# A change to a kernel

A Trainium2 kernel in raw Bass. Each change is traced through the code before it is run; then its result is given, and at the end why.

## The inputs

From the reference program:

~~~python
D_MODEL = 1024
BATCH = 1
SEQ = 2048
DEPTH = 1
D_MIX = D_MODEL
D_GLA = D_MIX // 2
D_CONV = D_MIX - D_GLA
GLA_HEADS = 4
GLA_DV = D_GLA // GLA_HEADS
GLA_DK = GLA_DV // 2
GLA_DQK = GLA_HEADS * GLA_DK
GLA_LOWRANK = 16
GATE_NORMALIZER = 16.0
CHUNK = 64
CONF_KERNEL = 31
CONF_GROUPS = 4
FFN_HIDDEN = 2816
FFN_KERNEL = 3
N_MOD = 6
EPS = 1e-6
SPLITS = (GLA_DQK, 2 * GLA_DQK, 2 * GLA_DQK + D_GLA, 2 * GLA_DQK + 2 * D_GLA,
          2 * GLA_DQK + 2 * D_GLA + GLA_LOWRANK)
IN_COLS = 2 * GLA_DQK + 2 * D_GLA + GLA_LOWRANK + 2 * D_CONV
kernel_name = "hymba_gla_conformer_convffn_adaln"
_drawn_inputs = setup_inputs
def setup_inputs(seed: int = 0) -> dict:
    key = jax.random.key(seed)
    ks = jax.random.split(key, 22)
    def nrm(k, shape, scale):
        return jax.random.normal(k, shape, jnp.float32) * scale
    F2 = 2 * FFN_HIDDEN
    return {
        "x": nrm(ks[0], (BATCH, SEQ, D_MODEL), 1.0),
        "c": nrm(ks[1], (BATCH, D_MODEL), 1.0),
        "ada_w": nrm(ks[2], (DEPTH, D_MODEL, N_MOD * D_MODEL), D_MODEL ** -0.5),
        "ada_b": nrm(ks[3], (DEPTH, N_MOD * D_MODEL), 0.02),
        "norm1_g": 1.0 + nrm(ks[4], (DEPTH, D_MODEL), 0.02),
        "w_in": nrm(ks[5], (DEPTH, D_MODEL, IN_COLS), D_MODEL ** -0.5),
        "w_alpha": nrm(ks[6], (DEPTH, GLA_LOWRANK, GLA_DQK), GLA_LOWRANK ** -0.5),
        "b_alpha": nrm(ks[7], (DEPTH, GLA_DQK), 0.1),
        "gla_norm_g": 1.0 + nrm(ks[8], (DEPTH, GLA_DV), 0.02),
        "conf_dw_w": nrm(ks[9], (DEPTH, CONF_KERNEL, D_CONV), CONF_KERNEL ** -0.5),
        "conf_dw_b": nrm(ks[10], (DEPTH, D_CONV), 0.02),
        "conf_gn_g": 1.0 + nrm(ks[11], (DEPTH, D_CONV), 0.02),
        "conf_gn_b": nrm(ks[12], (DEPTH, D_CONV), 0.02),
        "conf_pw_w": nrm(ks[13], (DEPTH, D_CONV, D_CONV), D_CONV ** -0.5),
        "conf_pw_b": nrm(ks[14], (DEPTH, D_CONV), 0.02),
        "w_out": nrm(ks[15], (DEPTH, D_MIX, D_MODEL), D_MIX ** -0.5),
        "norm2_g": 1.0 + nrm(ks[16], (DEPTH, D_MODEL), 0.02),
        "w_up": nrm(ks[17], (DEPTH, D_MODEL, F2), D_MODEL ** -0.5),
        "ffn_dw_w": nrm(ks[18], (DEPTH, FFN_KERNEL, F2), FFN_KERNEL ** -0.5),
        "ffn_dw_b": nrm(ks[19], (DEPTH, F2), 0.02),
        "w_down": nrm(ks[20], (DEPTH, FFN_HIDDEN, D_MODEL), FFN_HIDDEN ** -0.5),
        "final_g": 1.0 + nrm(ks[21], (D_MODEL,), 0.02),
    }
def setup_inputs(seed=0):
    import zlib
    import numpy as np
    out = dict(_drawn_inputs(seed))
    spreads = {}
    factors = {'norm1_g': 3.88,
     'gla_norm_g': 7.395,
     'conf_dw_b': 27.143,
     'conf_gn_g': 64.0,
     'conf_gn_b': 64.0,
     'conf_pw_b': 57.264,
     'norm2_g': 13.232,
     'ffn_dw_b': 14.087,
     'final_g': 7.694}
    for name, (base, spread) in spreads.items():
        noise = np.random.default_rng([zlib.crc32(name.encode()), seed]).standard_normal(out[name].shape)
        drawn = base * np.exp(spread * noise) if base else spread * noise
        out[name] = __import__('jax').numpy.asarray(drawn.astype(out[name].dtype))
    for name, factor in factors.items():
        out[name] = (out[name] * factor).astype(out[name].dtype)
    return out
~~~

## The kernel

This version passes the check below. Parts that the changes do not touch are left out, as marked.

~~~python
from contextlib import ExitStack
import concourse.bass as bass
from concourse import mybir
F32 = mybir.dt.float32
F32R = mybir.dt.float32r
U8 = mybir.dt.uint8
ALU = mybir.AluOpType
ACT = mybir.ActivationFunctionType
P = 128
SEQ, D = 2048, 1024
KD = D // P
HALF = 1024
NHALF = SEQ // HALF
TT = HALF // P
NB = HALF // 512
CHUNK = 64
NCH = HALF // CHUNK
HEADS, DK, DV = 4, 64, 128
LOWRANK = 16
# ... lines 20 to 33 left out
S_U = 1
S_QK = 9
S_V = 13
S_G = 17
S_PW = 21
S_OUT = 25
S_FFN = 33
NSLAB = S_FFN + 3 * HT
PER = dict(
    raw_in0=16 * NSLAB // 3, raw_in1=16 * NSLAB // 3, raw_in2=16 * NSLAB // 3,
# ... lines 44 to 50 stand in the diff
    v_tr=4, v_ready=4, qk_in=4,
    sc_zero=1, sckt_done=TT, sckt_read=TT, kv_done=TT, state_ready=2 * TT, o_done=TT,
    o_sq=8, o_scaled=8, o_ss=4, o_ln=2, o_rstd=4, o_gated=4,
    cent_done=4, cent_sq=4, cent_out=4, var_done=4, gn_ln=4, gn_rstd=4, gn_done=4, gn_silu=4, pwin_hi=4, pwin_lo=4,
# ... lines 55 to 61 left out
def build(nc, x, c, ada_w, ada_b, norm1_g, w_in, w_alpha, b_alpha, gla_norm_g, conf_dw_w, conf_dw_b,
          conf_gn_g, conf_gn_b, conf_pw_w, conf_pw_b, w_out, norm2_g, w_up, ffn_dw_w, ffn_dw_b, w_down,
          final_g, out):
    with ExitStack() as ctx:
        def sb(name, shape, dt=F32):
            return ctx.enter_context(nc.sbuf_tensor(name, shape, dt))
        sem = {n: ctx.enter_context(nc.semaphore(n)) for n in PER}
        once = {n: ctx.enter_context(nc.semaphore(n)) for n in (
            "vec_in", "ident_zero", "ident_ready", "mask_one", "mask_tri", "mask_ready", "ones_set", "center_ready",
            "consts_set", "vec_tr", "vec_ready", "c_in", "c_silu", "mod_acc", "mod_sum", "mod_ready", "scale_ready",
            "alpha_in", "ada_in0", "ada_in1", "ada_in2")}
        def at(name, h, k, passed=0):
            const = h * PER[name] + k + CREDIT.get(name, 0)
            return sem[name], passed + const if const else passed
        arena_at = -(-nc.sbuf_base // 32) * 32
        arena = sb("arena", [P, 15650])
        act_hi = sb("act_hi", [P, KD, HALF], F32R)
        act_lo = sb("act_lo", [P, KD, HALF], F32R)
        resid = sb("resid", [P, TT, D])
# ... lines 81 to 85 left out
        ones = sb("ones", [P, P])
# ... lines 87 to 91 left out
        mod = sb("mod", [P, 6 * KD])
        scale1 = sb("scale1", [P, KD])
        scale2 = sb("scale2", [P, KD])
        alpha = sb("alpha", [LOWRANK, 256])
        c_col = sb("c_col", [P, KD])
        stat = sb("stat", [P, 2 * TT])
# ... lines 98 to 102 left out
        c_act = sb("c_act", [P, KD])
        def view(at_, n):
            return arena[:, at_:at_ + n]
        q_in = view(0, 2048).rearrange("p (a t) -> p a t", a=2)
# ... lines 107 to 110 left out
        conv_buf = [view(10240 + i * USLOT, USLOT) for i in range(5)]
        scanmask = q_st[:, 2, :]
        a_lr = q_st[:, 0, :]
        cum = resid[:, 4:6, :]
        v_tok = resid[:, 0:4, :].rearrange("p a b -> p (a b)").rearrange("p (t c) -> p t c", t=TT)
        gate = resid[:, 4:8, :]
        def over(name, at_):
            return nc.alloc_sbuf_tensor_at(name, [P, 2, HALF], F32R, offset=arena_at + 4 * at_)
        pwin_hi = [over("pwin_hi0", 4096), over("pwin_hi1", 8192)]
        pwin_lo = [over("pwin_lo0", 6144), over("pwin_lo1", 0)]
        UB = 1026
        s_at = 4 * UB + 3072
        xhat = [view(t * D if t < 6 else s_at + 4096 + (t - 6) * D, D) for t in range(TT)]
        final_row = view(s_at + 4096 + 2048, D)
        u_buf = [[view((2 * b + i) * UB, UB) for i in range(2)] for b in range(2)]
        c_buf = [view(4 * UB + i * 1024, 1024) for i in range(2)]
        gt2_row = view(4 * UB + 2048, 1024)
# ... lines 128 to 137 left out
        ps = [ctx.enter_context(nc.psum_tensor(f"ps{i}", [P, 1024], F32)) for i in range(4)]
# ... lines 139 to 144 left out
        def slab_src(s):
            if s >= S_OUT:
                w, col = w_out2, (s - S_OUT) * P
            elif s >= S_PW:
                w, col = pw2, (s - S_PW) * P
            elif s >= S_QK:
                w, col = w_in2, (s - S_QK) * P
            elif s >= S_U:
                i = (s - S_U) // 2
                w, col = w_in2, (COL_UVAL if (s - S_U) % 2 else COL_UGATE) + i * P
# ... lines 155 to 159 left out
        ADA_N = 256
        ADA_1, ADA_ALL = 2 * D // ADA_N, 6 * D // ADA_N
        def ada_buf(n):
            if n < ADA_1:
                buf = view((6144, 8192, 13320)[n % 3], 2048)
            else:
                t = (0, 2, 6)[n % 3]
# ... lines 167 to 182 stand in the diff
        @block.sync
        def _(sp):
            sp.dma_start(c_col[:, :], c.rearrange("o (p k) -> (o p) k", p=P)).then_inc(once["c_in"], 16)
            ada_v = ada2.rearrange("(p k) n -> p k n", p=P)
            def load_ada(n):
                if n >= 3:
                    sp.wait_ge(once["mod_acc"], KD * (n - 2))
                sp.dma_start(ada_buf(n), ada_v[:, :, n * ADA_N:(n + 1) * ADA_N]).then_inc(once[f"ada_in{n % 3}"], 16)
            for n in range(3):
                load_ada(n)
            sp.dma_start(vec_rows(0)[0:8, :], rows(norm1_g)).then_inc(once["vec_in"], 16)
            sp.dma_start(vec_rows(0)[8:16, :], rows(norm2_g)).then_inc(once["vec_in"], 16)
            sp.dma_start(vec_rows(0)[16:64, :], rows(ada_b)).then_inc(once["vec_in"], 16)
            sp.dma_start(vec_rows(0)[64:65, :], gla_norm_g).then_inc(once["vec_in"], 16)
            sp.dma_start(vec_rows(0)[65:67, :], rows(b_alpha)).then_inc(once["vec_in"], 16)
            for n, v in enumerate((conf_dw_b, conf_gn_g, conf_gn_b, conf_pw_b)):
                sp.dma_start(vec_rows(0)[67 + 4 * n:71 + 4 * n, :], rows(v)).then_inc(once["vec_in"], 16)
            sp.dma_start(vec_rows(0)[83:127, :], rows(ffn_dw_b)).then_inc(once["vec_in"], 16)
            sp.dma_start(vec_rows(1)[0:124, :], conf_dw_w[0].rearrange("k (a p) -> (k a) p", p=P)).then_inc(once["vec_in"], 16)
            ffn_rows = ffn_dw_w[0].rearrange("k (a p) -> (k a) p", p=P)
            sp.dma_start(vec_rows(2)[0:88, :], ffn_rows[0:88, :]).then_inc(once["vec_in"], 16)
            sp.dma_start(vec_rows(3)[0:44, :], ffn_rows[88:132, :]).then_inc(once["vec_in"], 16)
            sp.dma_start(alpha[:, :], w_alpha[0]).then_inc(once["alpha_in"], 16)
            for n in range(3, ADA_1):
                load_ada(n)
            def load(h, s, slot, src, k=0, n=1024):
                sp.wait_ge(*at("split_done", h, s - 2, k))
                dst = raw[slot][:, 0:n]
                if len(src.shape) == 3:
                    dst = dst.rearrange("p (k n) -> p k n", n=P)
                sp.dma_start(dst, src).then_inc(sem[f"raw_in{slot}"], 16)
            up_v = w_up2.rearrange("(k p) n -> p k n", p=P)
            for h in range(NHALF):
                for s in range(S_FFN):
                    load(h, s, s % 3, slab_src(s), n=512 if S_PW <= s < S_OUT else 1024)
                    if h == 0 and 2 <= s < 10:
                        for i in range(2):
                            load_ada(ADA_1 + 2 * (s - 2) + i)
# ... lines 221 to 227 left out
                up(0, S_FFN, 0)
                with sp.Fori(0, NG // 2) as gg:
                    for b in range(2):
# ... lines 231 to 237 stand in the diff
        def _(pool):
            pool.sem_inc(sem["split_done"], CREDIT["split_done"])
            nc.gpsimd.memset(ident[:, :], 0.0).then_inc(once["ident_zero"], 1)
# ... lines 241 to 252 left out
            def split(h, s, k, kr, n=1024, down=None, downs=0):
                slot = s % 3
                pool.wait_ge(*at(f"raw_in{slot}", h, 16 * (s // 3 + 1), kr * 16))
                r = raw[slot][:, 0:n]
                if down is not None:
                    nc.gpsimd.tensor_tensor(r, r, gt2_row, ALU.mult).then_inc(sem["down_scaled"], 1)
                    pool.wait_ge(*at("down_scaled", h, down + 1, downs))
                pool.wait_ge(*at("slab_done", h, s - 2, k))
                pool.sem_inc(sem["slot_taken"], 1)
                nc.gpsimd.tensor_scalar(w_hi[slot][:, 0:n], r, 1.0, 0.0, ALU.mult, ALU.add).then_inc(sem["split_hi"], 1)
# ... lines 263 to 284 stand in the diff
                        s0 = S_FFN + 4 + 6 * b
                        for i in range(4):
                            split(h, s0 + i, gg * 12, gg * 4)
                        for i in range(4, 6):
                            split(h, s0 + i, gg * 12, gg * 4, down=2 * b + i - 4, downs=gg * 4)
                for i in range(2):
                    split(h, NSLAB - 2 + i, 0, 0, down=HT - 2 + i)
# ... lines 292 to 294 left out
        def _(pe):
            for n in ("slab_done", "y_tr", "down_done"):
                pe.sem_inc(sem[n], CREDIT[n])
            mm = nc.tensor.matmul
            pe.wait_ge(once["vec_in"], 13 * 16)
            pe.wait_ge(once["ident_ready"], 1)
            for n, r in enumerate((127, 124, 88, 44)):
                last = nc.tensor.transpose(ps[3][:, n * P:n * P + r], vec_rows(n)[0:r, :], ident[0:r, 0:r])
            last.then_inc(once["vec_tr"], 1)
            def mod_sum(first, last):
                for n in range(first, last):
# ... lines 306 to 312 stand in the diff
            def norm_transposes(h, w, blk):
# ... lines 314 to 320 stand in the diff
                    for t in range(4):
                        last = nc.tensor.transpose(dst[:, t * P:(t + 1) * P],
                                                   xhat[4 * blk + t][:, k * P:(k + 1) * P], ident[:, :])
                    last.then_inc(sem["norm_tr"], 1)
            def act_in(k):
                return act_hi[:, k, :], act_lo[:, k, :]
            def pw_in(k):
                return pwin_hi[k // 2][:, k % 2, :], pwin_lo[k // 2][:, k % 2, :]
            def project(dst, slot, K, src=act_in, ready=(), between=None):
                wh = w_hi[slot][:, :].rearrange("p (k n) -> p k n", n=P)
                wl = w_lo[slot][:, :].rearrange("p (k n) -> p k n", n=P)
                for nb in range(NB):
                    if nb and between is not None:
                        between()
                    cols = slice(nb * 512, nb * 512 + 512)
                    for k in range(K):
                        if (nb, k) in ready:
                            pe.wait_ge(*ready[nb, k])
                        hi, lo = src(k)
                        mm(dst[:, cols], wh[:, k, :], hi[:, cols], start=(k == 0), stop=False)
                        mm(dst[:, cols], wh[:, k, :], lo[:, cols], start=False, stop=False)
                        last = mm(dst[:, cols], wl[:, k, :], hi[:, cols], start=False, stop=(k == K - 1))
                last.then_inc(sem["slab_done"], 1)
            def slab(h, s, ready=(), between=None):
# ... lines 345 to 351 stand in the diff
                for t in range(TT):
                    last = nc.tensor.transpose(dst[:, t * P:(t + 1) * P], src[:, t * P:(t + 1) * P], ident[:, :])
                last.then_inc(sem[done], 1)
# ... lines 355 to 367 left out
            def scores(h, tt):
# ... lines 369 to 371 left out
                for head in range(HEADS):
                    hp, hd = head // 2, head % 2
                    d = slice(64 * hd, 64 * hd + 64)
                    mm(ps[2][:, hd * 512 + hp * P:hd * 512 + hp * P + P], k_in[d, hp, tok], q_in[d, hp, tok],
                       start=True, stop=True)
                for hp in range(2):
                    last = nc.tensor.transpose(ps[2][:, (2 + hp) * P:(3 + hp) * P], k_out[:, hp, tok], ident[:, :])
                last.then_inc(sem["sckt_done"], 1)
            def keys_values(h, tt):
# ... lines 381 to 383 left out
                for par in range(2):
                    t = slice(64 * par, 64 * par + 64)
                    for head in range(HEADS):
                        hp, hd = head // 2, head % 2
                        last = mm(ps[3][64 * hd:64 * hd + 64, par * 512 + hp * P:par * 512 + hp * P + P],
                                  k_out[t, hp, tt * P + 64 * hd:tt * P + 64 * hd + 64], v_tok[t, tt, head * DV:(head + 1) * DV],
                                  start=True, stop=True)
                last.then_inc(sem["kv_done"], 1)
            def outputs(h, tt):
# ... lines 393 to 395 left out
                for hp in range(2):
                    at_ = tt % 4 * 2 * P
                    dst = ps[hp][:, at_:at_ + 2 * P].rearrange("p (d q) -> p d q", d=2)
                    for hd in range(2):
                        head = 2 * hp + hd
                        mm(dst[:, hd, :], v_tok[:, tt, head * DV:(head + 1) * DV], sc_sb[tt % 2][:, hd, hp, :],
                           start=(hd == 0), stop=False)
                    for ch in (2 * tt, 2 * tt + 1):
                        st = state0 if ch == 0 else state[:, ch % 4]
                        last = mm(dst[:, :, ch % 2 * CHUNK:(ch % 2 + 1) * CHUNK], st[:, hp, :],
                                  q_st[:, 2 * hp:2 * hp + 2, ch * CHUNK:(ch + 1) * CHUNK], start=False, stop=(ch % 2 == 1))
                last.then_inc(sem["o_done"], 1)
            def over_partitions(dst, weights, src, done):
                for nb in range(NB):
                    cols = slice(nb * 512, nb * 512 + 512)
                    last = mm(dst[:, cols], weights[:, :], src[:, cols], start=True, stop=True)
                last.then_inc(sem[done], 1)
# ... lines 413 to 421 left out
            def variance(h, i):
                pe.wait_ge(*at("cent_sq", h, i + 1))
                if i < 2:
                    pe.wait_ge(*at("cent_out", h, i + 1))
                else:
                    pe.wait_ge(*at("o_scaled", h, 8))
                over_partitions(ps[i % 2 + (2 if i < 2 else 0)], ones, t_buf[i % 2], "var_done")
            def o_squares(h, head):
# ... lines 430 to 434 left out
                over_partitions(ps[2 + head % 2], ones, (q_in if head < 2 else k_in)[:, head % 2, :], "o_ss")
            def normed_ready(h, w):
                return {(nb, k): at("h_lo", h, w * 16 + 8 * nb + k + 1) for nb in range(NB) for k in range(KD)}
            def up(h, s, k, ht, b, ready=(), between=None):
                for i in range(2):
                    pe.wait_ge(*at("split_done", h, s + i + 1, k))
                    pe.wait_ge(*at("pfree0" if i else "pfree1", h, (17 if i else 16) + b, ht))
                    project(ps[0 if i else 1], (s + i) % 3, KD, ready=() if i else ready,
                            between=None if i else between)
            def down(h, s, k, par, g, g0):
                pe.wait_ge(*at("split_done", h, s + 2, k))
                pe.wait_ge(*at("s_lo", h, 2 * g0 + 2, g * 2))
                for tt in range(TT):
                    pe.wait_ge(*at("down_added", h, g0 * TT + tt - 1, g * TT))
                    tok = slice(tt * P, (tt + 1) * P)
                    for nb in range(2):
                        dst = ps[2 + tt % 2][:, nb * 512:(nb + 1) * 512]
                        cols = slice(nb * 512, (nb + 1) * 512)
                        for b in range(2):
                            wh, wl = w_hi[(s + b) % 3], w_lo[(s + b) % 3]
                            mm(dst, s_hi[par][:, b, tok], wh[:, cols], start=(b == 0), stop=False)
                            mm(dst, s_hi[par][:, b, tok], wl[:, cols], start=False, stop=False)
                            last = mm(dst, s_lo[par][:, b, tok], wh[:, cols], start=False, stop=(b == 1))
                            if (tt, nb, b) == (TT - 1, 1, 0):
                                last.then_inc(sem["slab_done"], 1)
                    last.then_inc(sem["down_done"], 1)
                pe.wait_ge(*at("down_done", h, g0 * TT + TT, g * TT))
                pe.sem_inc(sem["slab_done"], 1)
            for h in range(NHALF):
# ... lines 464 to 466 left out
                slab(h, S_A, ready=normed_ready(h, 0), between=lambda: norm_transposes(h, 0, 1))
                slab(h, S_U)
                pe.wait_ge(once["alpha_in"], 16)
                pe.wait_ge(*at("pfree0", h, 1))
                for a in range(2):
                    for nb in range(NB):
                        cols = slice(nb * 512, nb * 512 + 512)
                        last = mm(ps[2 + a][:, cols], alpha[:, a * P:(a + 1) * P], a_lr[0:LOWRANK, cols],
                                  start=True, stop=True)
# ... lines 476 to 484 stand in the diff
                        centered(h, 0)
                        centered(h, 1)
                    if s == S_G + 2:
                        variance(h, 0)
                        variance(h, 1)
                pe.wait_ge(*at("qk_in", h, 4))
                pe.wait_ge(*at("v_ready", h, 4))
                pe.wait_ge(*at(pf(S_PW - 1)[0], h, pf(S_PW - 1)[1] + 1))
                pe.wait_ge(*at(pf(S_PW - 2)[0], h, pf(S_PW - 2)[1] + 1))
                pe.wait_ge(*at("gn_ln", h, 2))
# ... lines 495 to 498 left out
                        scores(h, tt + 1)
                    outputs(h, tt)
# ... lines 501 to 511 stand in the diff
                slab(h, S_PW + 2)
                slab(h, S_PW + 3)
                pe.wait_ge(*at("o_lo", h, 4))
                for s in range(S_OUT, S_FFN):
                    slab(h, s, ready={(0, 4): at("pwout_lo", h, 3), (0, 7): at("pwout_lo", h, 4)} if s == S_OUT else ())
# ... lines 517 to 520 left out
                up(h, S_FFN, 0, 0, 0, ready=normed_ready(h, 1), between=lambda: norm_transposes(h, 1, 1))
                pe.wait_ge(*at("gt2_diag", h, 1))
                pe.wait_ge(*at("hs_ready", h, 32))
                for nb in range(2):
                    last = mm(ps[3][:, nb * 512:nb * 512 + 512], ones[:, :], gt2_row[:, nb * 512:nb * 512 + 512],
                              start=True, stop=True)
                last.then_inc(sem["gt2_tr"], 1)
                up(h, S_FFN + 2, 0, 0, 1)
                pe.wait_ge(*at("gt2_ready", h, 1))
                with pe.Fori(0, NG // 2) as gg:
                    for p in range(2):
                        for b in range(2):
                            up(h, S_FFN + 4 + 6 * p + 2 * b, gg * 12, gg * 4, 2 * p + 2 + b)
                        down(h, S_FFN + 8 + 6 * p, gg * 12, p, gg * 2, p)
                down(h, NSLAB - 2, 0, (NG - 1) % 2, 0, NG - 1)
        @block.scalar
# ... lines 537 to 551 stand in the diff
            A(fw[:, 0:88], ps[3][:, 2 * P:2 * P + 88], ACT.Copy)
            A(fw[:, 88:132], ps[3][:, 3 * P:3 * P + 44], ACT.Copy).then_inc(once["vec_ready"], 1)
            act.wait_ge(once["vec_ready"], 1)
            act.wait_ge(once["consts_set"], 1)
            def squares(h, w, tiles):
                for t in tiles:
                    n = w * TT + t
                    if n:
                        act.wait_ge(*at("sumsq", h, n))
                    if w == 0 and t % 2 == 0:
                        act.wait_ge(*at(f"x_in{t // 2}", h, 16))
                    dst = (junk, t_buf[1][:, 0:EARLY], t_buf[0][:, 0:D - EARLY])[w]
                    src = (xhat[t], resid[:, t, 0:EARLY], resid[:, t, EARLY:D])[w]
                    A(dst, src, ACT.Square, accum_out=stat[:, w // 2 * TT + t:w // 2 * TT + t + 1]).then_inc(sem["sumsq"], 1)
            def rstd(h, n, cols, source):
                act.wait_ge(*source)
                lo, hi = cols
                A(stat[:, TT + lo:TT + hi], stat[:, lo:hi], ACT.Ln, bias=eps_col[:, 0:1], scale=1.0 / D).then_inc(sem["ln_done"], 1)
                act.wait_ge(*at("ln_done", h, n))
# ... lines 571 to 576 stand in the diff
                for b in range(2):
                    for t in range(4 * b, 4 * b + 4):
                        act.wait_ge(*at("down_added", h, (NG - 1) * TT + t + 1))
                        if t:
                            act.wait_ge(*at("final_sq", h, t))
                        A(junk, resid[:, t, :], ACT.Square, accum_out=fstat[:, t:t + 1]).then_inc(sem["final_sq"], 1)
# ... lines 583 to 594 left out
            def free(s, ins):
                ins.then_inc(sem[pf(s)[0]], 1)
            def sigmoid(h, i):
                s = S_U + 2 * i
# ... lines 599 to 602 left out
            for h in range(NHALF):
                if h == 0:
                    x_rstd(0)
                act.wait_ge(once["scale_ready"], 1)
                act.wait_ge(once["mask_ready"], 1)
# ... lines 608 to 614 stand in the diff
                    A(q_in[:, a, :], ps[2 + a][:, :], ACT.Abs, bias=b)
                    ins = A(k_in[:, a, :], ps[2 + a][:, :], ACT.Identity, bias=b)
                ins.then_inc(sem["z_read"], 1)
# ... lines 618 to 627 left out
                A(k_out, k_out, ACT.Exp, scale=1.0 / GATE)
                cum_c = cum.rearrange("p a (c t) -> p a c t", t=CHUNK)
                A(decay[:, :, :], cum_c[:, :, :, CHUNK - 1], ACT.Exp, scale=1.0 / GATE)\
# ... lines 631 to 637 stand in the diff
                    A(v_tok[:, :, i * DV:(i + 1) * DV], ps[2 + i % 2][:, :].rearrange("p (t c) -> p t c", t=TT),
                      ACT.Copy).then_inc(sem["v_ready"], 1)
                act.wait_ge(*at("u_split", h, 8))
# ... lines 641 to 657 left out
                def gn_rstd(first):
                    for i in (first, first + 1):
                        act.wait_ge(*at("var_done", h, i + 1))
                        A(t_buf[i % 2], ps[i % 2 + (2 if i < 2 else 0)][:, :], ACT.Ln, bias=eps_col[:, 0:1])\
                            .then_inc(sem["gn_ln"], 1)
                    for i in (first, first + 1):
                        act.wait_ge(*at("gn_ln", h, i + 1))
# ... lines 665 to 684 left out
                def o_rstd(first):
                    for head in (first, first + 1):
                        act.wait_ge(*at("o_ss", h, head + 1))
                        ins = A(ps[2 + head % 2][:, :], ps[2 + head % 2][:, :], ACT.Ln, bias=eps_col[:, 0:1])
                    ins.then_inc(sem["o_ln"], 1)
                    act.wait_ge(*at("o_ln", h, first // 2 + 1))
                    for head in (first, first + 1):
# ... lines 692 to 714 left out
                for m in range(KD):
# ... lines 716 to 718 left out
                    if m == KD - 1:
                        act.wait_ge(*at("sumsq", h, 2 * TT))
                    free(s, A(t_buf[m % 2], ps[s % 2][:, :], ACT.Copy, scale=mod[:, 16 + m:17 + m]))
                    if m == KD - 2:
                        act.wait_ge(*at("y_added", h, EARLY // P))
                        squares(h, 1, range(TT))
                act.wait_ge(*at("y_added", h, KD))
                squares(h, 2, range(TT))
                rstd(h, 3, (0, TT), at("sum_all", h, 1))
                modulate(h, 1, scale2, 24)
                def conv_in(s, k, ht, b):
                    for i in range(2):
# ... lines 731 to 734 left out
                        u, src = u_buf[b % 2][i], ps[0 if i else 1]
                        A(u[:, 0:2], ffn_halo[:, bass.ds(n, 1), :].rearrange("p a t -> p (a t)"), ACT.Copy).then_inc(sem["u_in"], 1)
                        act.wait_ge(*at("u_in", h, 2 * b + i + 1, ht * 2))
                        A(u[:, 2:UB], src[:, :], ACT.Copy)
                        A(ffn_halo[:, bass.ds(n, 1), :].rearrange("p a t -> p (a t)"), src[:, HALF - 2:HALF], ACT.Copy)
                        A(c_buf[i], src[:, :], ACT.Identity, scale=fw[:, bass.ds(n + 4 * HT, 1)],
# ... lines 741 to 743 left out
                conv_in(S_FFN, 0, 0, 0)
                act.wait_ge(*at("gt2_tr", h, 1))
                A(gt2_row, ps[3][:, :], ACT.Copy).then_inc(sem["gt2_ready"], 1)
                conv_in(S_FFN + 2, 0, 0, 1)
                with act.Fori(0, NG // 2) as gg:
                    for p in range(2):
                        for b in range(2):
                            conv_in(S_FFN + 4 + 6 * p + 2 * b, gg * 12, gg * 4, 2 * p + 2 + b)
                act.wait_ge(*at("s_lo", h, HT))
                act.wait_ge(*at("down_done", h, (NG - 1) * TT))
                if h < NHALF - 1:
                    load_x(h + 1)
                act.dma_start(final_row, final_g.partition_broadcast(P)).then_inc(sem["fg_in"], 16)
                if h < NHALF - 1:
# ... lines 758 to 761 left out
        def _(dve):
            V = nc.vector
            for n in ("h_lo", "conv_ready", "down_added", "y_added", "pwout_lo"):
                dve.sem_inc(sem[n], CREDIT[n])
            V.memset(ones[:, :], 1.0 / P).then_inc(once["ones_set"], 1)
# ... lines 767 to 769 left out
            V.memset(eps_col[:, :], EPS).then_inc(once["consts_set"], 1)
            dve.wait_ge(once["ident_ready"], 1)
            dve.wait_ge(once["ones_set"], 1)
# ... lines 773 to 798 stand in the diff
            def split(h, hi, lo, src, name, n, passed=0):
                V.tensor_copy(hi, src).then_inc(sem[name + "_hi"], 1)
                dve.wait_ge(*at(name + "_hi", h, n, passed))
                V.tensor_tensor(lo, src, hi.bitcast(F32), ALU.subtract).then_inc(sem[name + "_lo"], 1)
            def split_norm(h, w):
                for j in range(16):
                    blk, k = j // 8, j % 8
                    cols = slice(blk * 512, blk * 512 + 512)
                    dve.wait_ge(*at("hs_ready", h, w * 16 + j + 1))
                    split(h, act_hi[:, k, cols], act_lo[:, k, cols], hs[j % 2], "h", w * 16 + j + 1)
            def mod_ready(first, src, scale, col, gain):
                n = src.shape[1]
                V.scalar_tensor_tensor(mod[:, first:first + n], src, float(P), vecs[:, V_ADAB + first:V_ADAB + first + n],
                                       ALU.mult, ALU.add)\
                    .then_inc(once["mod_ready"], 1)
                dve.wait_ge(once["mod_ready"], 2 if first else 1)
                V.scalar_tensor_tensor(scale[:, :], mod[:, col:col + 8], 1.0, vecs[:, gain:gain + 8], ALU.add, ALU.mult)\
                    .then_inc(once["scale_ready"], 1)
            dve.wait_ge(once["c_silu"], 1)
            mod_acc(0, ADA_1)
            for h in range(NHALF):
                if h == 0:
                    for t in range(4):
                        normed(0, 0, t)
# ... lines 823 to 828 stand in the diff
                    mod_acc(ADA_1, ADA_1 + 2)
                V.memset(scanmask, 1.0).then_inc(sem["mask_set"], 1)
                dve.wait_ge(*at("mask_set", h, 1))
                V.memset(scanmask[:, 0:HALF:CHUNK], 0.0).then_inc(sem["mask_set"], 1)
                dve.wait_ge(*at("slab_done", h, S_A + 1))
                V.tensor_copy(a_lr[0:LOWRANK, :], ps[0][0:LOWRANK, :]).then_inc(sem["pfree0"], 1)
# ... lines 835 to 841 stand in the diff
                dve.wait_ge(*at("log_decay", h, 1))
                if h:
                    dve.wait_ge(*at("cum_stored", h, 0))
                for a in range(2):
                    ins = V.tensor_tensor_scan(cum[:, a, :], scanmask, k_in[:, a, :], 0.0, ALU.mult, ALU.add)
                ins.then_inc(sem["cum_ready"], 1)
# ... lines 848 to 861 left out
                def glu(i):
                    s = S_U + 2 * i + 1
                    buf = conv_buf[i + 1]
                    V.tensor_copy(buf[:, 0:HALO], conv_halo[:, i, :])
                    dve.wait_ge(*at("slab_done", h, s + 1))
                    dve.wait_ge(*at(pf(s - 1)[0], h, pf(s - 1)[1] + 1))
                    V.tensor_tensor(buf[:, HALO:HALO + HALF], ps[s % 2][:, :], t_buf[i % 2], ALU.mult)\
# ... lines 869 to 871 left out
                    V.tensor_copy(conv_halo[:, i, :], buf[:, HALF:HALF + HALO]).then_inc(sem["u_split"], 1)
                BEFORE_GLA = 4 * TAPS - 21
                def taps(first, last):
                    for n in range(first, last):
                        i, k = n // TAPS, n % TAPS
                        dst = conv_buf[i][:, 0:HALF]
                        src = conv_buf[i + 1][:, k:k + HALF]
                        w = cw[:, 4 * k + i:4 * k + i + 1]
                        if k == 0:
                            dve.wait_ge(*at("u_split", h, 2 * i + 2))
                            ins = V.tensor_scalar(dst, src, w, vecs[:, V_CB + i:V_CB + i + 1], ALU.mult, ALU.add)
                        else:
                            ins = V.scalar_tensor_tensor(dst, src, w, dst, ALU.mult, ALU.add)
                        ins.then_inc(sem["conv_tap"], 1)
                        dve.wait_ge(*at("conv_tap", h, n + 1))
                def queries(a):
                    s = S_QK + a
                    dve.wait_ge(*at("slab_done", h, s + 1))
                    q = ps[s % 2]
                    V.scalar_tensor_tensor(q_in[:, a, :], q[:, :], DK ** -0.5, q_in[:, a, :], ALU.mult, ALU.mult)
                    for hd in range(2):
                        d = slice(64 * hd, 64 * hd + 64)
                        ins = V.scalar_tensor_tensor(q_st[d, 2 * a + hd, :], q[d, :], DK ** -0.5, cum[d, a, :],
                                                     ALU.mult, ALU.mult)
                    ins.then_inc(sem["qk_in"], 1)
                    dve.wait_ge(*at("qk_in", h, a + 1))
                    dve.sem_inc(sem[pf(s)[0]], 1)
                def keys(a):
                    s = S_QK + 2 + a
                    dve.wait_ge(*at("slab_done", h, s + 1))
                    V.tensor_tensor(k_in[:, a, :], ps[s % 2][:, :], k_in[:, a, :], ALU.mult)
# ... lines 903 to 913 stand in the diff
                taps(cut[3], cut[4])
                if h == 0:
                    dve.wait_ge(once["mod_sum"], ADA_ALL)
                    mod_ready(2 * ADA_1, ps[3][:, 0:2 * (ADA_ALL - ADA_1)], scale2, 32, V_G2)
# ... lines 918 to 920 left out
                taps(cut[4], cut[5])
                queries(1)
                taps(cut[5], cut[6])
                keys(0)
                taps(cut[6], cut[7])
# ... lines 926 to 929 left out
                def gn_scale(i):
                    dve.wait_ge(*at("cent_out", h, i + 1))
                    dve.wait_ge(*at("gn_rstd", h, i + 1))
                    V.tensor_tensor(conv_buf[i][:, 0:HALF], conv_buf[i][:, 0:HALF], t_buf[i % 2], ALU.mult)\
                        .then_inc(sem["gn_done"], 1)
                taps(cut[7], 89)
# ... lines 936 to 947 left out
                def update_state(tt):
                    dve.wait_ge(*at("kv_done", h, tt + 1))
                    dve.wait_ge(*at("o_done", h, tt))
                    for par in range(2):
# ... lines 952 to 954 left out
                        for hp in range(2):
                            ins = V.scalar_tensor_tensor(new[:, hp, :], old[:, hp, :], decay[:, hp, ch:ch + 1],
                                                         ps[3][:, par * 512 + hp * P:par * 512 + hp * P + P],
                                                         ALU.mult, ALU.add)
                        ins.then_inc(sem["state_ready"], 1)
                        dve.wait_ge(*at("state_ready", h, ch + 1))
                def scale_o(j):
                    dve.wait_ge(*at("o_sq", h, 2 * j + 2))
                    for hp in range(2):
                        for hd in range(2):
                            g = gate[:, 2 * hp + hd, j * 2 * P:(j + 1) * 2 * P].rearrange("p (t q) -> p t q", t=2)
                            ins = V.scalar_tensor_tensor(g, o_bank(hp, j)[:, hd], vecs[:, V_GLAG:V_GLAG + 1], g,
                                                         ALU.mult, ALU.mult)
                        ins.then_inc(sem["o_scaled"], 1)
# ... lines 969 to 985 left out
                def split_pwin(i):
                    dve.wait_ge(*at("gn_silu", h, i + 1))
                    split(h, pwin_hi[i // 2][:, i % 2, :], pwin_lo[i // 2][:, i % 2, :], conv_buf[i][:, 0:HALF],
# ... lines 989 to 998 left out
                def gate_o(head):
                    dve.wait_ge(*at("o_rstd", h, head + 1))
                    V.tensor_tensor(gate[:, head, :], ps[2 + head % 2][:, :], gate[:, head, :], ALU.mult)\
                        .then_inc(sem["o_gated"], 1)
                def split_o(head):
                    dve.wait_ge(*at("o_gated", h, head + 1))
                    split(h, act_hi[:, head, :], act_lo[:, head, :], gate[:, head, :], "o", head + 1)
                def split_pwout(i):
                    dve.wait_ge(*at(pf(S_PW + i)[0], h, pf(S_PW + i)[1] + 1))
                    split(h, act_hi[:, 4 + i, :], act_lo[:, 4 + i, :], t_buf[i % 2], "pwout", i + 1)
# ... lines 1009 to 1020 left out
                for m in range(KD):
                    ins = V.tensor_scalar(gt2_row[:, m * P:(m + 1) * P], ident[:, :], mod[:, 40 + m:41 + m], float(P),
                                          ALU.mult, ALU.mult)
                ins.then_inc(sem["gt2_diag"], 1)
                dve.wait_ge(*at("x_again", h, 64))
                for m in range(KD):
                    dve.wait_ge(*at("y_tr", h, m + 1))
                    col = resid[:, :, m * P:(m + 1) * P]
                    V.tensor_tensor(col, ps[2 + m % 2][:, :].rearrange("p (t c) -> p t c", t=TT), col, ALU.add)\
# ... lines 1030 to 1036 stand in the diff
                def add_down(g, g0, first=0, last=TT):
                    for tt in range(first, last):
                        dve.wait_ge(*at("down_done", h, g0 * TT + tt + 1, g * TT))
                        V.tensor_tensor(resid[:, tt, :], ps[2 + tt % 2][:, :], resid[:, tt, :], ALU.add)\
                            .then_inc(sem["down_added"], 1)
                def hidden(ht, b, g, g0, adds=False):
                    for i in range(2):
# ... lines 1044 to 1048 left out
                        V.scalar_tensor_tensor(c_buf[i], u[:, 1:1 + HALF], fw[:, bass.ds(n + 2 * HT, 1)], c_buf[i],
                                               ALU.mult, ALU.add).then_inc(sem["conv_half"], 1)
                        dve.wait_ge(*at("conv_half", h, 2 * b + i + 1, ht * 2))
                        V.scalar_tensor_tensor(c_buf[i], u[:, 0:HALF], fw[:, bass.ds(n, 1)], c_buf[i],
                                               ALU.mult, ALU.add).then_inc(sem["conv_ready"], 1)
# ... lines 1054 to 1057 left out
                    V.tensor_tensor(c_buf[1], c_buf[0], c_buf[1], ALU.mult).then_inc(sem["s_prod"], 1)
# ... lines 1059 to 1064 left out
                    split(h, s_hi[par][:, bb, :], s_lo[par][:, bb, :], c_buf[1], "s", b + 1, ht)
# ... lines 1066 to 1071 left out
                        for b in range(2):
                            hidden(gg * 4, 2 * p + 2 + b, gg * 2, p + 1, adds=(b == 1))
                for tt in range(TT):
# ... lines 1075 to 1082 stand in the diff
def kernel(**inputs):
    import numpy as _np
    import concourse.bacc as _bacc
# ... lines 1086 to 1097 left out
~~~

## The check

Each version is built for the chip and then run in the instruction-level simulator with its race detector on. The run must end, and the outputs must be finite and agree with the reference within bounds. A version can fail by a data race, a semaphore race, a deadlock, NaN or inf, wrong values, a read of memory that it has not written, or a refusal by the build. The simulator fills memory that was never written with NaN and refuses most reads of bytes that still belong to an earlier tile.

## Change 1, to the kernel above

~~~diff
--- before.py
+++ after.py
@@ -44,7 +44,7 @@
     slot_taken=NSLAB, split_hi=NSLAB, split_done=NSLAB, down_scaled=HT, slab_done=NSLAB,
     pfree0=17 + HT, pfree1=16 + HT,
     x_in0=16, x_in1=16, x_in2=16, x_in3=16, x_again=64, fg_in=16, out_stored=16 * (TT - 2), cum_stored=16 * 2,
-    sumsq=3 * TT, sum_all=1, ln_done=3, rstd_ready=3, xh_ready=TT, xh_pool=TT,
+    sumsq=3 * TT, sum_all=1, ln_done=3, rstd_ready=3, xh_ready=2 * TT,
     final_sq=TT, final_ln=2, final_rstd=2, norm_tr=32, hs_ready=32, h_hi=32, h_lo=32,
     z_done=1, z_read=1, z_exp=1, zl_ready=1, mask_set=2, log_decay=1, cum_ready=1, ref_ready=1, ref_exp=1,
     last_ready=1, decay_ready=1, exps_ready=1, u_split=8, conv_tap=4 * TAPS,
@@ -167,16 +167,15 @@
                 buf = resid[:, t:t + 2, :].rearrange("p a b -> p (a b)")
             return buf.rearrange("p (k n) -> p k n", k=KD)
         def acc_buf(n):
-            if n < ADA_1:
-                at_ = 10240 + n % 4 * ADA_N
-            else:
-                at_ = (7168, 9216)[n % 8 // 4] + n % 4 * ADA_N
-            return view(at_, ADA_N)
+            at_ = 10240 + n % 2 * 2 * ADA_N if n < ADA_1 else (7168, 9216)[n % 4 // 2] + n % 2 * 2 * ADA_N
+            return view(at_, 2 * ADA_N).rearrange("p (a n) -> p a n", a=2)
+        SUM_AFTER = (S_U + 2, S_U + 5, S_U + 7, S_QK)
         EARLY = 6 * P
         def final_order(h):
             return (4, 5, 6, 7, 0, 1, 2, 3) if h < NHALF - 1 else tuple(range(TT))
-        def store(eng, h):
-            for n, t in enumerate(final_order(h)):
+        def store(eng, h, first, last):
+            for n in range(first, last):
+                t = final_order(h)[n]
                 eng.wait_ge(*at("final_done", h, n + 1))
                 eng.dma_start(out[0].rearrange("(a p) d -> p a d", p=P)[:, h * TT + t:h * TT + t + 1, :],
                               resid[:, t:t + 1, :]).then_inc(sem["cum_stored" if t in (4, 5) else "out_stored"], 16)
@@ -231,7 +230,7 @@
                         up(gg * 2 + (b + 1), S_FFN + 4 + 6 * b, gg * 12)
                         down(gg * 2 + b, S_FFN + 8 + 6 * b, gg * 12)
                 down(NG - 1, NSLAB - 2, 0)
-            store(sp, NHALF - 1)
+            store(sp, NHALF - 1, 0, TT)
             sp.wait_ge(sem["out_stored"], NHALF * PER["out_stored"])
             sp.wait_ge(sem["cum_stored"], NHALF * PER["cum_stored"])
         @block.gpsimd
@@ -263,22 +262,14 @@
                 pool.wait_ge(*at("split_hi", h, s + 1, k))
                 nc.gpsimd.tensor_tensor(w_lo[slot][:, 0:n], r, w_hi[slot][:, 0:n].bitcast(F32), ALU.subtract)\
                     .then_inc(sem["split_done"], 1)
-            def normed(h, w):
-                pool.wait_ge(*at("rstd_ready", h, 3 if w else 2))
-                for t in range(4, TT):
-                    nc.gpsimd.tensor_scalar(xhat[t], resid[:, t, :] if w else xhat[t], stat[:, TT + t:TT + t + 1], None,
-                                            ALU.mult).then_inc(sem["xh_pool"], 1)
             for h in range(NHALF):
-                normed(h, 0)
                 with pool.Fori(0, S_PW // 3) as j:
                     for i in range(3):
                         split(h, i, j * 3, j)
                 for s in range(S_PW, S_FFN):
                     split(h, s, 0, 0, n=512 if s < S_OUT else 1024)
-                for s in range(S_FFN, S_FFN + 3):
+                for s in range(S_FFN, S_FFN + 4):
                     split(h, s, 0, 0)
-                normed(h, 1)
-                split(h, S_FFN + 3, 0, 0)
                 pool.wait_ge(*at("gt2_ready", h, 1))
                 with pool.Fori(0, NG // 2) as gg:
                     for b in range(2):
@@ -306,7 +297,9 @@
                     pe.wait_ge(once["mod_acc"], KD * (n + 1))
                     for m in range(2):
                         dst, j = (ps[0], 2 * n + m) if n < ADA_1 else (ps[3], 2 * (n - ADA_1) + m)
-                        ins = mm(dst[:, j:j + 1], acc_buf(n)[:, m * P:(m + 1) * P], ones[:, 0:1], start=True, stop=True)
+                        for a in range(2):
+                            ins = mm(dst[:, j:j + 1], acc_buf(n)[:, a, m * P:(m + 1) * P], ones[:, 0:1],
+                                     start=(a == 0), stop=(a == 1))
                     ins.then_inc(once["mod_sum"], 1)
             pe.wait_ge(once["ones_set"], 1)
             mod_sum(0, ADA_1)
@@ -314,7 +307,7 @@
                 for j in range(8 * blk, 8 * blk + 8):
                     k = j % 8
                     if k == 0:
-                        pe.wait_ge(*at("xh_pool" if blk else "xh_ready", h, w * 4 + 4))
+                        pe.wait_ge(*at("xh_ready", h, w * TT + 4 * blk + 4))
                     if j >= 4:
                         pe.wait_ge(*at("hs_ready", h, w * 16 + j - 3))
                     dst = ps[2 + j % 4 // 2][:, j % 2 * 512:j % 2 * 512 + 512]
@@ -345,7 +338,7 @@
                 pe.wait_ge(*at("split_done", h, s + 1))
                 pe.wait_ge(*at(pf(s)[0], h, pf(s)[1]))
                 if S_PW <= s < S_OUT:
-                    project(ps[s % 2], s % 3, 4, src=pw_in)
+                    project(ps[s % 2], s % 3, 4, src=pw_in, ready=ready)
                 else:
                     project(ps[s % 2], s % 3, KD, ready=ready, between=between)
             def turn(src, dst, done):
@@ -476,9 +469,10 @@
                 last.then_inc(sem["z_done"], 1)
                 for s in range(S_U + 1, S_PW):
                     slab(h, s)
-                    if h == 0 and s in (S_U + 4, S_QK):
+                    if h == 0 and s in SUM_AFTER:
                         pe.wait_ge(*at("z_read", h, 1))
-                        mod_sum(*((ADA_1, ADA_1 + 8) if s < S_QK else (ADA_1 + 8, ADA_ALL)))
+                        first = ADA_1 + 4 * SUM_AFTER.index(s)
+                        mod_sum(first, first + 4)
                     if S_V < s <= S_V + 4:
                         turn_v(h, s - S_V - 1)
                     if s == S_G + 1:
@@ -501,11 +495,11 @@
                 centered(h, 2)
                 centered(h, 3)
                 variance(h, 2)
+                variance(h, 3)
                 o_squares(h, 0)
-                variance(h, 3)
                 o_squares(h, 1)
-                pe.wait_ge(*at("pwin_lo", h, 4))
-                slab(h, S_PW)
+                pe.wait_ge(*at("gn_ln", h, 4))
+                slab(h, S_PW, ready={(0, k): at("pwin_lo", h, k + 1) for k in range(4)})
                 slab(h, S_PW + 1)
                 o_squares(h, 2)
                 o_squares(h, 3)
@@ -537,15 +531,15 @@
         def _(act):
             A = nc.scalar.activation
             x_t = x[0].rearrange("(a p) d -> p a d", p=P)
-            def load_x(h):
-                for n in range(4):
+            def load_x(h, pieces=range(4)):
+                for n in pieces:
                     if h == 0:
-                        act.wait_ge(once[f"ada_in{n % 3}"], 16 * (n // 3 + 1))
+                        act.wait_ge(once["mod_acc"], KD * (n + 1))
                     dst = view(2 * n * D if n < 3 else s_at + 4096, 2 * D).rearrange("p (a d) -> p a d", a=2)
                     act.dma_start(dst, x_t[:, h * TT + 2 * n:h * TT + 2 * n + 2, :]).then_inc(sem[f"x_in{n}"], 16)
             act.wait_ge(once["c_in"], 16)
             A(c_act[:, :], c_col[:, :], ACT.Silu).then_inc(once["c_silu"], 1)
-            load_x(0)
+            load_x(0, (0, 1))
             act.wait_ge(once["vec_tr"], 1)
             A(vecs[:, :], ps[3][:, 0:127], ACT.Copy)
             A(cw[:, :], ps[3][:, P:P + 124], ACT.Copy)
@@ -571,6 +565,8 @@
                 A(stat[:, TT + lo:TT + hi], stat[:, TT + lo:TT + hi], ACT.Exp, scale=-0.5).then_inc(sem["rstd_ready"], 1)
             def x_rstd(h):
                 for b in range(2):
+                    if h == 0 and b:
+                        load_x(0, (2, 3))
                     squares(h, 0, range(4 * b, 4 * b + 4))
                     rstd(h, b + 1, (4 * b, 4 * b + 4), at("sumsq", h, 4 * b + 4))
             def final_rstd(h):
@@ -608,7 +604,7 @@
                 modulate(h, 0, scale1, 0)
                 if h:
                     final_rstd(h - 1)
-                    store(act, h - 1)
+                    store(act, h - 1, 0, 2)
                 act.wait_ge(*at("z_done", h, 1))
                 for a in range(2):
                     b = vecs[:, V_BA + a:V_BA + a + 1]
@@ -631,7 +627,11 @@
                     .then_inc(sem["decay_ready"], 1)
                 act.wait_ge(*at("decay_ready", h, 1))
                 A(cum, cum, ACT.Exp, scale=1.0 / GATE).then_inc(sem["exps_ready"], 1)
+                if h:
+                    store(act, h - 1, 2, 5)
                 sigmoid(h, 2)
+                if h:
+                    store(act, h - 1, 5, TT)
                 sigmoid(h, 3)
                 def v_ready(i):
                     act.wait_ge(*at("v_tr", h, i + 1))
@@ -773,26 +773,27 @@
             V.tensor_tensor(center[:, :], ident[:, :], ones[:, :], ALU.subtract).then_inc(once["center_ready"], 1)
             def mod_acc(first, last):
                 for n in range(first, last):
-                    if 4 <= n < ADA_1:
+                    if 2 <= n < ADA_1:
+                        dve.wait_ge(once["mod_sum"], n - 1)
+                    elif n >= ADA_1 + 4:
                         dve.wait_ge(once["mod_sum"], n - 3)
-                    elif n >= ADA_1 + 8:
-                        dve.wait_ge(once["mod_sum"], n - 7)
                     dve.wait_ge(once[f"ada_in{n % 3}"], 16 * (n // 3 + 1))
                     buf, acc = ada_buf(n), acc_buf(n)
                     for k in range(KD):
-                        if k == 0:
-                            ins = V.tensor_scalar(acc, buf[:, k, :], c_act[:, k:k + 1], None, ALU.mult)
+                        if k < 2:
+                            ins = V.tensor_scalar(acc[:, k, :], buf[:, k, :], c_act[:, k:k + 1], None, ALU.mult)
                         else:
-                            dve.wait_ge(once["mod_acc"], KD * n + k)
-                            ins = V.scalar_tensor_tensor(acc, buf[:, k, :], c_act[:, k:k + 1], acc, ALU.mult, ALU.add)
+                            dve.wait_ge(once["mod_acc"], KD * n + k - 1)
+                            ins = V.scalar_tensor_tensor(acc[:, k % 2, :], buf[:, k, :], c_act[:, k:k + 1],
+                                                         acc[:, k % 2, :], ALU.mult, ALU.add)
                         ins.then_inc(once["mod_acc"], 1)
             def normed(h, w, t):
-                dve.wait_ge(*at("rstd_ready", h, 3 if w else 1))
+                dve.wait_ge(*at("rstd_ready", h, 3 if w else t // 4 + 1))
                 V.tensor_scalar(xhat[t], resid[:, t, :] if w else xhat[t], stat[:, TT + t:TT + t + 1], None, ALU.mult)\
                     .then_inc(sem["xh_ready"], 1)
-            def final_scale(h, tiles):
+            def final_scale(h, first, last):
                 dve.wait_ge(*at("fg_in", h, 16))
-                for t in tiles:
+                for t in final_order(h)[first:last]:
                     dve.wait_ge(*at("final_rstd", h, t // 4 + 1))
                     V.scalar_tensor_tensor(resid[:, t, :], resid[:, t, :], fstat[:, TT + t:TT + t + 1], final_row,
                                            ALU.mult, ALU.mult).then_inc(sem["final_done"], 1)
@@ -823,6 +824,8 @@
                     dve.wait_ge(once["vec_ready"], 1)
                     dve.wait_ge(once["mod_sum"], ADA_1)
                     mod_ready(0, ps[0][:, 0:2 * ADA_1], scale1, 8, V_G1)
+                    for t in range(4, TT):
+                        normed(0, 0, t)
                     dve.wait_ge(once["mask_ready"], 1)
                 split_norm(h, 0)
                 if h == 0:
@@ -835,7 +838,7 @@
                 if h == 0:
                     mod_acc(ADA_1 + 2, ADA_1 + 4)
                 else:
-                    final_scale(h - 1, final_order(h - 1))
+                    final_scale(h - 1, 0, 2)
                 dve.wait_ge(*at("mask_set", h, 2))
                 dve.wait_ge(*at("zl_ready", h, 1))
                 V.scalar_tensor_tensor(k_in, k_in, 0.0, q_in, ALU.min, ALU.subtract).then_inc(sem["log_decay"], 1)
@@ -903,11 +906,13 @@
                     V.tensor_tensor(k_out[:, a, :], ps[s % 2][:, :], k_out[:, a, :], ALU.mult).then_inc(sem["qk_in"], 1)
                     dve.wait_ge(*at("qk_in", h, a + 3))
                     dve.sem_inc(sem[pf(s)[0]], 1)
-                cut = (0, 8, 18, 26, 26, 30, 36, 42) if h == 0 else (0, 10, 25, 40, 46, 51, 57, 63)
+                cut = (0, 9, 20, 29, 29, 33, 39, 45) if h == 0 else (0, 8, 22, 37, 43, 48, 54, 60)
                 for i in range(4):
                     glu(i)
                     if h == 0:
                         mod_acc(ADA_1 + (4, 6, 8, 12)[i], ADA_1 + (6, 8, 12, 16)[i])
+                    elif i == 0:
+                        final_scale(h - 1, 2, TT)
                     if i < 3:
                         taps(cut[i], cut[i + 1])
                 dve.wait_ge(*at("exps_ready", h, 1))
@@ -1030,7 +1035,7 @@
                         .then_inc(sem["y_added"], 1)
                 dve.wait_ge(*at("sumsq", h, 3 * TT))
                 V.tensor_tensor(stat[:, 0:TT], stat[:, 0:TT], stat[:, TT:2 * TT], ALU.add).then_inc(sem["sum_all"], 1)
-                for t in range(4):
+                for t in range(TT):
                     normed(h, 1, t)
                 dve.wait_ge(*at("slab_done", h, S_FFN))
                 split_norm(h, 1)
@@ -1075,8 +1080,11 @@
                     add_down(0, NG - 1, tt, tt + 1)
                     if h < NHALF - 1 and 3 <= tt < 7:
                         normed(h + 1, 0, tt - 3)
-                if h == NHALF - 1:
-                    final_scale(h, final_order(h))
+                if h < NHALF - 1:
+                    for t in range(4, TT):
+                        normed(h + 1, 0, t)
+                else:
+                    final_scale(h, 0, TT)
 _INS = ["x", "c", "ada_w", "ada_b", "norm1_g", "w_in", "w_alpha", "b_alpha", "gla_norm_g", "conf_dw_w", "conf_dw_b",
         "conf_gn_g", "conf_gn_b", "conf_pw_w", "conf_pw_b", "w_out", "norm2_g", "w_up", "ffn_dw_w", "ffn_dw_b",
         "w_down", "final_g"]
~~~

### Trace

1. Hunks in order.
- PER: `xh_pool` goes, `xh_ready=2 * TT`.
- `acc_buf` becomes two 256-wide rows, 2 slots below ADA_1 and 4 above. `SUM_AFTER` is added, and `store` takes an index range.
- SP: `store(sp, NHALF - 1, 0, TT)`.
- Pool: `normed` is removed.
- PE: `mod_sum` accumulates two matmuls per column; `norm_transposes` waits on `xh_ready`; pw slabs take `ready`; mod sums come in four blocks; `variance(h, 3)` precedes `o_squares(h, 0)`; `gn_ln` 4 replaces the single `pwin_lo` 4 wait.
- ACT: `load_x` is throttled by `mod_acc` and split in two; stores are split 0-2, 2-5, 5-8.
- DVE: `mod_acc` runs two chains, `normed` covers all tiles, `final_scale` is split, and the tap cuts move.

2. Acc addresses. For n<8 the slots are 10240 and 10752, ending at 11264. The x piece n=3 starts at s_at+4096 = 7176+4096 = 11272, so there is no overlap. The ada buffers end at 10240 and restart at 13320. For n≥8 the slots are 7168, 7680, 9216, 9728: the same 2048 words as before.

3. Acc reuse. n=2 reuses n=0's slot and waits `mod_sum` 1, which is sum 0 done; n=7 waits 6, sum 5 done. n=12 reuses n=8's slot and waits `n - 3` = 9; n=23 waits 20, sum 19 done. Each is exact. n=8..11 overwrite old ada bytes that only DVE read, after the last load into them was awaited.

4. Chains. k=0 and k=1 write separate rows. k=2 waits KD*n+1, so k=0 is complete; k=3 waits KD*n+2; k=7 waits KD*n+6, so k=5 is complete. PE waits KD*(n+1), all eight. `load_ada(n)` waits KD*(n-2), all reads of buffer n-3.

5. PSUM sums. Could `start` on the second column damage the first? The Trainium skill's PSUM page says `first_mm` clears bits of the bank, not data. Column j finishes its a=0, a=1 pair before column j+1 starts, so no open group is cut.

6. Can the mod chain stall in half 0? After slab 3 PE sums 8..11; DVE did these before `glu(0)`. DVE then does 12,13, needing `mod_sum` 9,10: available. After `glu(1)` it does 14,15, needing 11,12. PE after slab 6 needs 12..15 accumulated; slab 6 needs ps[0], freed by `glu(1)`. DVE after `glu(2)` (slabs 5, 6) does 16..19, needing 13..16. PE after slab 8 sums these. DVE after `glu(3)` (slabs 7, 8) does 20..23, needing 17..20. PE after slab 9 takes them. No cycle on this pair.

7. The SP side of the same chain. At s=5 it loads ada 14,15 and waits 96,104, hence accumulation 12, which needs the sum after slab 3: already loaded. At s=7, ada 18,19 wait 128,136, hence accumulation 16: `glu(2)` and slab 6, both loaded. At s=9, ada 22,23 wait 160,168, hence accumulation 20: `glu(3)` and `mod_sum` 17 after slab 8. Each slab load precedes its ada loads, so the queue moves.

8. Startup. ACT issues `c_silu` before `load_x(0, (0, 1))`, so DVE can reach `mod_acc` 16. DVE n=2 needs PE's first sum, which follows the vector transposes and `ones_set`; none waits on ACT's x loads. Pieces 2,3 wait 24 and 32, well below 64. Before tile 4 is squared, `x_in2` must reach 16, so its data has landed.

9. Counts of `xh_ready`. Each half gives 8 for w=0 and 8 for w=1. PE waits 4, 8, 12, 16 plus 16h. The increments for h+1 follow the w=1 ones of h on DVE. `normed(0, 0, 4..7)` waits `rstd_ready` 2, and ACT's b=1 part does not wait on DVE's later work. For half 1, `rstd_ready` 2 comes from the x statistics of h+1. The call site of `x_rstd(h + 1)` is left out.

10. Removed Pool waits. With `normed` gone, the first splits no longer follow `rstd_ready` 2. They touch only raw, w_hi and w_lo, guarded by `raw_in`, `slab_done` and `split_hi`. Do `vec_rows` share those bytes? The definition is left out. Old code issued all x loads before `vec_tr` and ran the first four ada accumulations with no `mod_sum` wait, so arena 0..13320 is largely excluded; nothing printed places the rows in a weight slot. For w=1 the new DVE writes keep the `rstd_ready` 3 wait that Pool had, after all `y_added`.

11. `final_scale(h - 1, 2, TT)` after `glu(0)`. Is `final_row` still intact? It is 13320..14344. Five conv buffers from 10240 fit in 15650, so USLOT ≤ 1082, and conv_buf[1], which `glu(0)` writes, ends at or below 12404. `glu(1)` writes conv_buf[2] later on the same engine, and each intervening tap waits `conv_tap`. The row survives.

12. Resid in half 1. Order is 4,5,6,7,0,1,2,3. Tiles 4,5 are scaled and stored first, and the scan into `cum` waits `cum_stored` 32, both full increments. Tiles 6,7,0..3 are untouched until v_tok and gate writes, which follow the stores on ACT. `v_ready` itself has no `out_stored` wait; it would have to sit in lines left out near its calls, needed in the old form too.

13. Could the split stores hang? ACT waits `final_done` 5 before `sigmoid(h, 2)`. DVE needs slab 2 and sigmoid 0 for `glu(0)`; sigmoids 0 and 1 must be called earlier in lines left out, since only 2 and 3 remain here. DVE waits `exps_ready` only after all glus, and ACT has already incremented it. `final_rstd` was done earlier. No cycle.

14. Norm output. `variance(h, 3)` keeps its waits and targets ps[1]; `o_squares(h, 0)` targets ps[2]. ACT's `o_ln` needs heads 0 and 1 together, and head 1 came after variance 3 before, so nothing gained a dependency on head 0 alone. Slab S_PW=21 writes ps[1], last read by the Ln of i=3: `gn_ln` 4 covers it. ps[0] is covered by the Ln of i=2.

15. Pw operands. `(0, k)` waits `pwin_lo` k+1 before reading block k, and lo follows hi in `split`. nb=1 reads only blocks already awaited. `project` receives `ready` by keyword.

16. Taps. The cuts are contiguous. Half 1's `taps(22, 37)` follows `glu(2)`; n≥31 reads conv_buf[2], ready, and writes conv_buf[1], whose reads by taps 0..30 are done. `taps(cut[7], 89)` starts from 45 or 60.

17. Weighing. No printed line fails. The riskiest new access is the late read of `final_row`, closed by conv_buf[1] ending before 13320 and by DVE order. Remaining doubt is on lines left out: the `out_stored` wait and the place of `vec_rows`. The forecast is a pass.

Verdict before the run: it passes the check (chance of passing: 82 in 100).

### Result

The version passed the check.

## Why change 1 passed

A near version failed with a data race:

~~~text
PsumBankConflict: PSUM bank conflict (core 0): PE WRITE(ps1) and the earlier Activation READ(ps1) both use PSUM bank 2, partitions 0-31, and nothing orders them: the earlier instruction is Activation instruction #84 and engine PE is only synchronized with Activation instructions through #82.
Prior Instruction I-7739 : ACT Activation wait:S[var_done]>=4 out=[dt.float32@tmp_set+1024:[[2048, 128], [1, 1024]]] in=[dt.float32@ps1_set:[[1024, 128], [1, 1024]], dt.float32@eps_col_set:[[1, 128], [1, 1]], 1, 0] func=ActivationFunctionType.Ln  update:S[gn_ln]++1
[cut]
~~~

From that version to this one:

~~~diff
--- before.py
+++ after.py
@@ -499,4 +499,5 @@
                 o_squares(h, 0)
                 o_squares(h, 1)
+                pe.wait_ge(*at("gn_ln", h, 4))
                 slab(h, S_PW, ready={(0, k): at("pwin_lo", h, k + 1) for k in range(4)})
                 slab(h, S_PW + 1)
@@ -906,11 +907,11 @@
                     dve.wait_ge(*at("qk_in", h, a + 3))
                     dve.sem_inc(sem[pf(s)[0]], 1)
-                cut = (0, 9, 20, 29, 29, 33, 39, 45) if h == 0 else (0, 10, 21, 36, 42, 47, 53, 59)
+                cut = (0, 9, 20, 29, 29, 33, 39, 45) if h == 0 else (0, 8, 22, 37, 43, 48, 54, 60)
                 for i in range(4):
                     glu(i)
                     if h == 0:
                         mod_acc(ADA_1 + (4, 6, 8, 12)[i], ADA_1 + (6, 8, 12, 16)[i])
-                    elif i < 2:
-                        final_scale(h - 1, (2, 5)[i], (5, 8)[i])
+                    elif i == 0:
+                        final_scale(h - 1, 2, TT)
                     if i < 3:
                         taps(cut[i], cut[i + 1])
~~~

The easiest place to break is `slab(h, S_PW, ...)`. S_PW is 21, so `ps[s % 2]` is ps[1]. That tensor still holds the result of `variance(h, 3)`, which ACT reads with `ACT.Ln` and follows with `.then_inc(sem["gn_ln"], 1)`.

The kernel before the change stopped PE at `pwin_lo` 4. Split 3 follows `gn_silu` 4, so that wait very likely came after the fourth Ln; the silu lines are left out. The new per-block waits let the first matmul start at `pwin_lo` 1, which says nothing about tile 3. `pe.wait_ge(*at("gn_ln", h, 4))` restores the order.

The near version lacks that line. It also differs in half 1's tap cuts and in where `final_scale` runs, both on DVE and neither a wait of PE on ACT's Ln. Its message names the pair: the PE write of ps1 against I-7739, the Ln with `wait:S[var_done]>=4` that increments `gn_ln`. PE was ordered only through Activation #82, and the read is #84. Bank 2 is the first bank of ps[1], which the nb=0 matmuls write.

The deciding rule is in the message: two engines' accesses to one PSUM bank and partitions must be ordered. The Trainium skill's PSUM page agrees: a TensorE write meeting a ScalarE read in the same bank and quadrant raises `PSUM_COLLISION`, with no hardware arbitration. No chip run of either version: not run.

The trace in hindsight. The forecast was right. Step 14 decided it: "Slab S_PW=21 writes ps[1], last read by the Ln of i=3: `gn_ln` 4 covers it", the same pair that the near version's message names. Steps 9, 10, 12 and 13 leaned partly on left-out lines: the `x_rstd(h + 1)` call, the place of `vec_rows`, the `out_stored` wait and the early sigmoid calls. The pass settles in the simulator that none of these raced, hung or spoiled the output; it settles nothing about the chip.

To carry over. When one wait for the last of several operands is split into a wait per operand, list what the old wait also ordered, above all the other engine's last read of the PSUM tensor about to be written, and check that a wait still covers it.
